# A change to a kernel

A Trainium2 kernel in Tile. Each change is traced through the code before it is run; then its result is given, and at the end why.

## The inputs

From the reference program:

~~~python
D_MODEL = 1024
BATCH = 1
SEQ = 2048
DEPTH = 1
DEC_BATCH = 8
DEC_SEQ = 8
PAST_LEN = 4096
PAGE_SIZE = 128
HEAD_DIM = 64
D_ATTN = D_MODEL // 2
D_RWKV = D_MODEL - D_ATTN
N_HEADS = D_ATTN // HEAD_DIM
N_KV_HEADS = 2
GQA_GROUP = N_HEADS // N_KV_HEADS
D_KV = N_KV_HEADS * HEAD_DIM
WINDOW = 128
BLOCK = 128
ROPE_THETA = 10000.0
RWKV_HEADS = D_RWKV // HEAD_DIM
D_DECAY_LORA = 32
D_A_LORA = 32
D_GATE_LORA = 96
D_SHIFT = 3 * D_RWKV + D_DECAY_LORA + D_A_LORA + D_GATE_LORA
D_IN = D_ATTN + 2 * D_KV + D_SHIFT
D_FF = 2816
CONV_W = 3
RMS_EPS = 1e-6
GN_EPS = 64e-5
NEG_INF = -1e30
kernel_name = "hymba_swa_sink_rwkv7_convffn_step"
_drawn_inputs = setup_inputs
def setup_inputs(seed: int = 0) -> dict:
    key = jax.random.key(seed)
    ks = jax.random.split(key, 32)
    nrm = lambda i, shape, s: jax.random.normal(ks[i], shape, jnp.float32) * s
    unif = lambda i, shape, lo, hi: jax.random.uniform(ks[i], shape, jnp.float32, lo, hi)
    L = DEPTH
    return {
        "x_prompt": nrm(0, (BATCH, SEQ, D_MODEL), 1.0),
        "x_sample": nrm(1, (DEC_BATCH, DEC_SEQ, D_MODEL), 1.0),
        "cache_k_win": nrm(2, (L, DEC_BATCH, WINDOW, N_KV_HEADS, HEAD_DIM), 1.0),
        "cache_v_win": nrm(3, (L, DEC_BATCH, WINDOW, N_KV_HEADS, HEAD_DIM), 1.0),
        "state_shift": nrm(4, (L, DEC_BATCH, D_SHIFT), 1.0),
        "state_wkv": nrm(5, (L, DEC_BATCH, RWKV_HEADS, HEAD_DIM, HEAD_DIM), 0.3),
        "state_conv": nrm(6, (L, DEC_BATCH, CONV_W - 1, D_FF), 1.0),
        "g_pre_mix": 1.0 + nrm(7, (L, D_MODEL), 0.05),
        "w_in": nrm(8, (L, D_MODEL, D_IN), D_MODEL ** -0.5),
        "attn_sinks": nrm(9, (L, N_HEADS), 0.5),
        "mu_shift": unif(10, (L, D_SHIFT), 0.0, 1.0),
        "w0": unif(11, (L, D_RWKV), -1.5, 1.5),
        "w_decay_up": nrm(12, (L, D_DECAY_LORA, D_RWKV), 0.1),
        "a0": nrm(13, (L, D_RWKV), 0.1),
        "w_a_up": nrm(14, (L, D_A_LORA, D_RWKV), 0.1),
        "w_g_up": nrm(15, (L, D_GATE_LORA, D_RWKV), D_GATE_LORA ** -0.5),
        "k_k": 0.85 + nrm(16, (L, D_RWKV), 0.05),
        "k_a": 1.0 + nrm(17, (L, D_RWKV), 0.05),
        "r_k": nrm(18, (L, RWKV_HEADS, HEAD_DIM), 0.1),
        "gn_w": 1.0 + nrm(19, (L, D_RWKV), 0.05),
        "gn_b": nrm(20, (L, D_RWKV), 0.01),
        "w_out": nrm(21, (L, D_MODEL, D_MODEL), D_MODEL ** -0.5),
        "g_post_mix": 1.0 + nrm(22, (L, D_MODEL), 0.05),
        "g_pre_ffn": 1.0 + nrm(23, (L, D_MODEL), 0.05),
        "w_ffn_in": nrm(24, (L, D_MODEL, 2 * D_FF), D_MODEL ** -0.5),
        "conv_w": nrm(25, (L, CONV_W, D_FF), CONV_W ** -0.5),
        "conv_b": nrm(26, (L, D_FF), 0.01),
        "w_ffn_out": nrm(27, (L, D_FF, D_MODEL), D_FF ** -0.5),
        "g_post_ffn": 1.0 + nrm(28, (L, D_MODEL), 0.05),
    }
def setup_inputs(seed=0):
    import zlib
    import numpy as np
    out = dict(_drawn_inputs(seed))
    spreads = {}
    factors = {'attn_sinks': 8.0, 'k_k': 4.585, 'gn_b': 7.68, 'conv_b': 8.0}
    for name, (base, spread) in spreads.items():
        noise = np.random.default_rng([zlib.crc32(name.encode()), seed]).standard_normal(out[name].shape)
        drawn = base * np.exp(spread * noise) if base else spread * noise
        out[name] = __import__('jax').numpy.asarray(drawn.astype(out[name].dtype))
    for name, factor in factors.items():
        out[name] = (out[name] * factor).astype(out[name].dtype)
    return out
~~~

## The kernel

This version passes the check below. Parts that the changes do not touch are left out, as marked.

~~~python
import math
from contextlib import ExitStack
import numpy as np
import concourse.bass as bass
import concourse.tile as tile
from concourse import mybir
F32 = mybir.dt.float32
F32R = mybir.dt.float32r
I32 = mybir.dt.int32
AF = mybir.ActivationFunctionType
ALU = mybir.AluOpType
AX = mybir.AxisListType
PSUM = bass.MemoryType.PSUM
DRAM = bass.MemoryType.DRAM
D = 1024
KT = 8
HD = 64
NH = 8
WIN = 128
DB = 8
DS = 8
NS = DB * DS
FF = 2816
NF = FF // 128
DSH = 1696
RMS_EPS = 1e-6
GN_EPS = 64e-5
T = 256
CH = 64
NC_ = T // CH
TW = T + NS
NB = T // 128
CDEC = math.exp(-0.5)
NEG = -1e30
UW, GT, GW = 288, 512, 512 + NS
XB, WB, WA, WC, XT = 11, 3, 2, 5, 6
V_MU, V_W0, V_A0, V_KK, V_KA, V_RK, V_GW, V_GB, V_GPRE = 0, 14, 18, 22, 26, 30, 34, 38, 42
NV = 50
def newton(v, out, src, scale, eps, tmp):
    x, t = tmp
    v.tensor_scalar(out=x, in0=src, scalar1=scale, scalar2=eps, op0=ALU.mult, op1=ALU.add)
    v.tensor_scalar(out=out.bitcast(I32), in0=x.bitcast(I32), scalar1=1, scalar2=None, op0=ALU.arith_shift_right)
    v.tensor_scalar(out=out.bitcast(I32), in0=out.bitcast(I32), scalar1=-1.0, scalar2=float(0x5F3759DF), op0=ALU.mult, op1=ALU.add)
    for _ in range(3):
        v.tensor_tensor(out=t, in0=out, in1=out, op=ALU.mult)
        v.scalar_tensor_tensor(out=t, in0=t, scalar=-0.5, in1=x, op0=ALU.mult, op1=ALU.mult)
        v.scalar_tensor_tensor(out=out, in0=t, scalar=1.5, in1=out, op0=ALU.add, op1=ALU.mult)
def rsqrt(nc, pool, out, src, scale, eps, n, p, tag="nr"):
    newton(nc.vector, out, src, scale, eps, [pool.tile([128, 8], F32, tag=tag, name=f"nr{i}", bufs=2)[:p, :n] for i in range(2)])
def groups(seq):
    return [(t0, min(GT, seq - t0) + (NS if t0 + GT >= seq else 0), t0 + GT >= seq) for t0 in range(0, seq, GT)]
def units(n):
    m = (n + UW - 1) // UW
    return [(i * (n // m), n // m) for i in range(m)]
class Seg:
    BUFS = {"k": 4}
    SHARED = {"v", "bv", "e", "arbk"}
    def __init__(self, c0, n, nb, nl, cl, sfx, scanm, prev, nxt):
        self.c0, self.n, self.nb, self.nl, self.cl, self.sfx = c0, n, nb, nl, cl, sfx
        self.scanm, self.prev, self.next = scanm, prev, nxt
class TagPools:
    def __init__(self, pools):
        self.pools = pools
    def tile(self, shape, dt, tag, **kw):
        return self.pools[tag].tile(shape, dt, tag=tag, **kw)
class Pools:
    EARLY = {"k", "r", "e1", "h", "ls0", "ls1", "cosT", "sinT", "dg", "rb", "e"}
    MID = {"q", "kx", "vt", "s", "pT", "sm"}
    def __init__(self, *pools):
        self.pools = pools
    def tile(self, shape, dt, tag, **kw):
        late, mid, early = self.pools
        return (early if tag in self.EARLY else mid if tag in self.MID else late).tile(shape, dt, tag=tag, **kw)
class Mixer:
    def __init__(self, tc, nc, a, seq, oT, pools):
        self.tc, self.nc, self.a, self.seq, self.oT = tc, nc, a, seq, oT
        self.cp, self.sp, self.pp, self.pa, self.dp = pools
        self.mp = self.sp
        self.gps = ExitStack()
        self.gp = self.gps.enter_context(tc.tile_pool(name="gp", bufs=2))
        self.banks = {}
        self.k_prev = None
        self.v_prev = None
        self.consts()
    def t2(self, name, w=512, p=128, dt=F32, tag="t2", bufs=None):
        t = self.sp.tile([128, w], dt, tag=tag, name=name, **({"bufs": bufs} if bufs else {}))
        return t if p == 128 else t[:p]
    def b4(self, shape, name, tag):
        return self.sp.tile(shape, F32, tag=tag, name=name, bufs={"G": 4, "s": 2, "Gs": 1, "st": 4}[tag])
    def ps(self, name, tag="wk"):
        tag = self.banks.get(tag, tag)
        pool = self.pa if tag == "at" else self.pp
        return pool.tile([128, 512], F32, tag=tag, name=name, bufs={"gm": 2, "in": 1, "at": 2, "wk": 2, "py": 1}[tag])
    def mixed(self, t0, n):
        g = min(t0 // GT, len(self.oT) - 1)
        return self.oT[g][:, :, t0 - GT * g:t0 - GT * g + n]
    def rsqrt(self, out, src, scale, eps, n, p=128, tag="nr"):
        rsqrt(self.nc, self.sp, out, src, scale, eps, n, p, tag)
    def consts(self):
        nc, cp, a = self.nc, self.cp, self.a
        for n, shape in (("vec", [128, NV]), ("ident", [128, 128]), ("ones", [128, 128])):
            t = cp.tile(shape, F32, name=n)
            nc.scalar.dma_start(out=t, in_=a[n])
            setattr(self, n, t)
        v = nc.vector
        vec = self.vec
        self.omu = cp.tile([128, 14], F32, name="omu")
        v.tensor_scalar(out=self.omu, in0=vec[:, V_MU:V_MU + 14], scalar1=-1.0, scalar2=1.0, op0=ALU.mult, op1=ALU.add)
        self.hw0 = cp.tile([128, 4], F32, name="hw0")
        v.tensor_scalar(out=self.hw0, in0=vec[:, V_W0:V_W0 + 4], scalar1=0.5, scalar2=None, op0=ALU.mult)
        self.ha0 = cp.tile([128, 4], F32, name="ha0")
        v.tensor_scalar(out=self.ha0, in0=vec[:, V_A0:V_A0 + 4], scalar1=0.5, scalar2=None, op0=ALU.mult)
        self.hkk = cp.tile([128, 4], F32, name="hkk")
        v.tensor_scalar(out=self.hkk, in0=vec[:, V_KK:V_KK + 4], scalar1=0.5, scalar2=None, op0=ALU.mult)
        self.hka = cp.tile([128, 4], F32, name="hka")
        v.tensor_scalar(out=self.hka, in0=vec[:, V_KA:V_KA + 4], scalar1=0.5, scalar2=None, op0=ALU.mult)
        self.oka = cp.tile([128, 4], F32, name="oka")
        v.tensor_scalar(out=self.oka, in0=vec[:, V_KA:V_KA + 4], scalar1=-0.5, scalar2=1.0, op0=ALU.mult, op1=ALU.add)
        self.scanm = cp.tile([128, TW], F32, name="scanm")
        nc.gpsimd.memset(self.scanm, 1.0)
        nc.gpsimd.memset(self.scanm[:, 0:T].rearrange("p (c t) -> p c t", t=CH)[:, :, 0:1], 0.0)
        nc.gpsimd.memset(self.scanm[:, T:TW].rearrange("p (c t) -> p c t", t=DS)[:, :, 0:1], 0.0)
        self.carry = cp.tile([128, 14, 1], F32, name="carry")
        nc.gpsimd.memset(self.carry, 0.0)
        self.nshift = cp.tile([128, 14, 8], F32, name="nshift")
        nc.gpsimd.memset(self.nshift, 0.0)
        self.S = []
        for i in range(2):
            s = cp.tile([128, 4, 128], F32, name=f"S{i}")
            nc.vector.memset(s, 0.0)
            self.S.append(s)
        self.si = 0
    def more_consts(self):
        nc, cp, a = self.nc, self.cp, self.a
        for n, shape in (("sel", [128, 32]), ("blockones", [128, 128]),
                         ("wkmask", [128, 128]), ("amask", [128, 256]), ("sink", [128, 8]), ("g_up", [96, 512]),
                         ("smask", [128, 128]), ("samask", [128, 160]), ("ssink", [128, 2]), ("sshift", [128, 14, 8])):
            t = cp.tile(shape, F32, name=n)
            nc.sync.dma_start(out=t, in_=a[n])
            setattr(self, n, t)
    def stacks(self):
# ... lines 142 to 147 left out
        for j in range(2):
            w = cp.tile([96, 512], F32R, name=f"lw{j}")
# ... lines 150 to 156 left out
        self.sel2 = cp.tile([40, 512], F32R, name="sel2")
        self.d2 = cp.tile([40, TW], F32R, name="d2")
# ... lines 159 to 162 left out
    def stack(self, t, s, j):
        nc = self.nc
        x = self.sp.tile([96, s.n], F32R, tag=f"ls{j}" + s.sfx, name="ls", bufs=1)
        q, o = slice(32 * j, 32 * j + 32), slice(32 - 32 * j, 64 - 32 * j)
        nc.scalar.copy(out=x[q], in_=t[q])
        nc.vector.tensor_copy(out=x[64:96], in_=t[q])
        nc.vector.tensor_tensor(out=x[o], in0=t[q], in1=x[q].bitcast(F32), op=ALU.subtract)
        return x
    def vcol(self, base, i, p=128):
        return self.vec[:p, base + i:base + i + 1]
    def prep_x(self, t0, n, c0):
        nc, sp, a = self.nc, self.sp, self.a
        xhi, xlo = self.xhi, self.xlo
        nt = (n + 127) // 128
        ss = sp.tile([128, 4], F32, tag="ss", name="ss", bufs=2)
# ... lines 178 to 184 left out
        rs = sp.tile([128, 4], F32, tag="rs", name="rs", bufs=2)
        self.rsqrt(rs[:w, :nt], ss[:w, :nt], 1.0 / D, RMS_EPS, nt, w)
        pb = self.ps("rb_ps", "in")
        for i in range(nt):
            dg = sp.tile([128, 128], F32, tag="dg", name="dg", bufs=1)
            nc.vector.tensor_scalar(out=dg[:w, :w], in0=self.ident[:w, :w], scalar1=rs[:w, i:i + 1], scalar2=None, op0=ALU.mult)
            nc.tensor.matmul(pb[:, i * 128:i * 128 + w], self.ones[:w, :], dg[:w, :w], start=True, stop=True)
        rb = self.t2("rb", w=T, tag="rb", bufs=1)
# ... lines 193 to 200 left out
    def gemm(self, src, m):
# ... lines 202 to 205 left out
        for k0 in (0, KT // 2):
            w = gp.tile([128, KT // 2, 128], F32, tag="w", name="w", bufs=6)
            nc.sync.dma_start(out=w[:, :, :m], in_=src[:, k0:k0 + KT // 2, :])
            wh = gp.tile([128, KT // 2, 128], F32R, tag="wh", name="wh", bufs=6)
            nc.scalar.copy(out=wh[:, :, :m], in_=w[:, :, :m])
            wl = gp.tile([128, KT // 2, 128], F32R, tag="wl", name="wl", bufs=6)
# ... lines 212 to 222 left out
    def f(self, s, tag, name, bufs):
        own = s.sfx and tag not in Seg.SHARED
        return self.sp.tile([128, s.n], F32, tag=tag + s.sfx if own else tag, name=name + s.sfx, bufs=Seg.BUFS.get(tag, 1) if own else bufs)
    def shift(self, i, pss, tag, bufs):
        nc, sp = self.nc, self.sp
        outs = []
        m = pss[0].shape[0]
        for s, ps in zip(self.segs, pss):
            r3 = lambda t: t.rearrange("p (b l) -> p b l", l=s.nl)
            out = self.f(s, tag, tag, bufs)
            h = sp.tile([128, s.nb, s.nl + 1], F32, tag="h" + s.sfx, name="h", bufs=2)[:m]
# ... lines 234 to 242 left out
    def rwkv_inputs(self):
        nc, a, v = self.nc, self.a, self.nc.vector
        segs = self.segs
        lo = self.shift(12, self.gemm(a["w_l"][:, :, 0:64], 64), "e", 6)
# ... lines 247 to 250 left out
        for s, t in zip(segs, sg):
# ... lines 252 to 254 left out
            s.EC = self.sp.tile([128, s.n // s.cl, 4], F32, tag="ec" + s.sfx, name="ec", bufs=2)
# ... lines 256 to 276 left out
    def pair_inputs(self, s, p, k, r, vt):
        nc, sp, v = self.nc, self.sp, self.nc.vector
# ... lines 279 to 290 left out
        e1 = sp.tile([128, n // s.cl, s.cl + 1], F32, tag="e1" + s.sfx, name="e1", bufs=2)
# ... lines 292 to 295 left out
        ar = sp.tile([128, n // 64, 128], F32, tag="arbk", name="ar", bufs=16)
        bk = sp.tile([128, n // 64, 128], F32, tag="arbk", name="bk", bufs=16)
# ... lines 298 to 316 left out
    def scores(self, G, ars, bks, mask):
        nc = self.nc
        pe, po = self.ps("sc_e"), self.ps("sc_o")
        for p in range(4):
            nc.tensor.matmul(pe[:, 128 * p:128 * p + 128], bks[p][0:64], ars[p][0:64], start=True, stop=True)
            nc.tensor.matmul(po[:, 128 * p:128 * p + 128], bks[p][64:128], ars[p][64:128], start=True, stop=True)
        m = mask.unsqueeze(1).to_broadcast([128, 4, 128])
        Gv = G.rearrange("p (q e) t -> p e q t", e=2)
        for i, ps in enumerate((pe, po)):
            nc.vector.tensor_tensor(out=Gv[:, i], in0=ps.rearrange("p (q t) -> p q t", t=128), in1=m, op=ALU.mult)
        return G
    def invert(self, Gs):
        nc, sp, v = self.nc, self.sp, self.nc.vector
        n = len(Gs)
        nb = n * 16
        dg = self.dp.tile([128, 1024], F32, tag="dg", name="dgr")
# ... lines 333 to 338 left out
        gb = sp.tile([128, 32, 32], F32, tag="iv", name="gb", bufs=2)
        nc.sync.dma_start(out=gb[:nb], in_=dg[:nb, :].rearrange("q (s t) -> q s t", t=32))
        tt = sp.tile([128, 32, 32], F32, tag="iv", name="tt", bufs=2)
        tmp = sp.tile([128, 256], F32, tag="ivt", name="tmp", bufs=1)
# ... lines 343 to 353 left out
        dx = self.dp.tile([128, 1024], F32, tag="dx", name="dxr")
        nc.sync.dma_start(out=dx[:nb, :], in_=xx[:nb].rearrange("q s t -> q (s t)"))
        dt = self.dp.tile([128, 1024], F32, tag="dt", name="dtr")
        nc.scalar.dma_start(out=dt[:nb, :], in_=tt[:nb].rearrange("q s t -> q (s t)"))
        for c, G in enumerate(Gs):
# ... lines 359 to 362 left out
            zt = sp.tile([64, 256], F32, tag="zt", name="zt", bufs=2)
# ... lines 364 to 374 left out
    def bk_tok(self, bks, name):
        nc = self.nc
        ps = self.ps("bkt")
        for p in range(4):
            nc.tensor.transpose(ps[:, 128 * p:128 * p + 128], bks[p], self.ident)
        t = self.t2(name, tag="bkt", bufs=2)
        nc.scalar.copy(out=t, in_=ps)
        return t
# ... lines 383 to 398 left out
    def outputs(self, py, G, uv, state):
        nc = self.nc
        hq = [slice(64 * h, 64 * h + 64) for h in range(NH)]
        for p in range(4):
            for i, (l, r) in enumerate(state(p)):
                nc.tensor.matmul(py[:, 128 * p:128 * p + 128], l, r, start=p == 0 and i == 0, stop=False)
        for h in range(NH):
            nc.tensor.matmul(py[:, hq[h]], G[:, h, 64:128], uv[:, hq[h]], start=False, stop=h == NH - 1)
    def chain(self, s, Gs):
        nc, sp, v = self.nc, self.sp, self.nc.vector
        AR, BK, V, EC = s.AR, s.BK, s.V, s.EC
        hh = [slice(0, 64), slice(64, 128)]
# ... lines 411 to 414 left out
        for c in range(NC_):
# ... lines 416 to 429 left out
            se = sp.tile([128, 4, 64], F32, tag="se", name="se", bufs=1)
# ... lines 431 to 441 left out
                py = self.ps("py", "py")
# ... lines 443 to 446 left out
    def groupnorm(self, y, w=128):
        nc, sp, v = self.nc, self.sp, self.nc.vector
        y3 = y[:w].rearrange("q (h d) -> q h d", d=HD)
        st = sp.tile([128, 8], F32, tag="st", name="st", bufs=4)[:w]
# ... lines 451 to 455 left out
        var = sp.tile([128, 8], F32, tag="st", name="var", bufs=4)[:w]
        v.tensor_reduce(out=var, in_=sq.rearrange("q (h d) -> q h d", d=HD), op=ALU.add, axis=AX.X)
        rs = sp.tile([128, 8], F32, tag="st", name="rsg", bufs=4)[:w]
        self.rsqrt(rs, var, 1.0 / HD, GN_EPS, 8, w, "nrg")
        v.tensor_tensor(out=y3, in0=y3, in1=rs.unsqueeze(2).to_broadcast([w, 8, HD]), op=ALU.mult)
    def finish(self, ys, s, t0):
        nc, v = self.nc, self.nc.vector
        n, BV, sg = s.n, s.BV, s.sg
        for p in range(0, 4, 2):
            pt, pg = self.ps("pt", "wk"), self.ps("pg", "wk")
            o = self.t2("fin", tag="rhs", bufs=2)
            o3, pt3, pg3 = [t.rearrange("q (j t) -> q j t", t=256)[:, :, 0:n] for t in (o, pt, pg)]
            for j in range(2):
                nc.tensor.matmul(pg3[:, j], self.g_up[:, 128 * (p + j):128 * (p + j) + 128], sg[0:96], start=True, stop=True)
            for j in range(2):
                for i, y in enumerate(ys):
                    w = min(128, n - 128 * i)
                    nc.tensor.transpose(pt3[:, j, 128 * i:128 * i + w], y[:w, 128 * (p + j):128 * (p + j) + 128], self.ident[:w, :w])
            for j in range(2):
                nc.scalar.activation(out=o3[:, j], in_=pt3[:, j], func=AF.Identity, scale=self.vcol(V_GW, p + j), bias=self.vcol(V_GB, p + j))
                nc.gpsimd.tensor_tensor(out=o3[:, j], in0=o3[:, j], in1=BV[p + j], op=ALU.add)
            v.tensor_tensor(out=o3, in0=o3, in1=pg3, op=ALU.mult)
            nc.sync.dma_start(out=self.mixed(t0, n)[4 + p:6 + p].rearrange("j q t -> q j t"), in_=o3)
    def qkv(self, g):
        nc, sp, a, v = self.nc, self.sp, self.a, self.nc.vector
        segs = self.segs
        for s in segs:
            c = self.seq if s.sfx else T * g
            s.tabs = [self.f(s, x, x, 1) for x in ("cosT", "sinT")]
            for t, x in zip(s.tabs, ("cosT", "sinT")):
                nc.scalar.dma_start(out=t, in_=a[x][:, c:c + s.n])
            s.q = sp.tile([128, 4, s.n], F32, tag="q" + s.sfx, name="q", bufs=1)
            s.kx = self.f(s, "kx", "kx", 2)
        for i in range(5):
            for s, ps in zip(segs, self.gemm(a["w_all"][12 + i], 128)):
                dst = s.q[:, i] if i < 4 else s.kx
                raw, sw = self.f(s, "e", "qraw", 6), self.f(s, "e", "qsw", 6)
                nc.scalar.copy(out=raw, in_=ps)
                for j in range(4):
                    o = 32 * (j ^ 1)
                    (nc.sync, nc.scalar)[j % 2].dma_start(out=sw[32 * j:32 * j + 32], in_=raw[o:o + 32])
                v.tensor_tensor(out=dst, in0=raw, in1=s.tabs[0], op=ALU.mult)
                v.tensor_tensor(out=sw, in0=sw, in1=s.tabs[1], op=ALU.mult)
                v.tensor_tensor(out=dst, in0=dst, in1=sw, op=ALU.add)
        for s, ps in zip(segs, self.gemm(a["w_all"][17], 128)):
            vraw = self.f(s, "e", "vraw", 6)
            nc.scalar.copy(out=vraw, in_=ps)
            w = min(s.n, 128)
            s.vts = sp.tile([w, s.n // w, 128], F32, tag="vt" + s.sfx, name="vts", bufs=1 if s.sfx else 2)
            pv = self.ps("pvt", "at")
            for i in range(s.n // w):
                nc.tensor.transpose(pv[:w, 128 * i:128 * i + 128], vraw[:, w * i:w * i + w], self.ident)
            nc.scalar.copy(out=s.vts, in_=pv[:w, 0:128 * (s.n // w)].rearrange("p (i d) -> p i d", d=128))
    def softmax(self, s, w, sink, nh, kw):
        nc, sp, v = self.nc, self.sp, self.nc.vector
        small = lambda n: sp.tile([128, 8], F32, tag="sm", name=n, bufs=10)[:w, :nh]
# ... lines 512 to 523 left out
    def attend(self, g, s):
        nc, sp, v = self.nc, self.sp, self.nc.vector
# ... lines 526 to 554 left out
        def values(i, kv, sk):
# ... lines 556 to 558 left out
            for kb in range(len(vs)):
                pt = self.ps("ppt", "at")
                for gi in range(4):
                    nc.tensor.transpose(pt[:, 128 * gi:128 * gi + 128], sk[:, gi, 128 * kb:128 * kb + 128], self.ident)
                pT = self.t2("pT", tag="pT", bufs=2)
                nc.scalar.copy(out=pT, in_=pt)
                nc.tensor.matmul(po[0][64 * kv:64 * kv + 64, :], vs[kb][:, 64 * kv:64 * kv + 64], pT, start=kb == 0, stop=kb == len(vs) - 1)
            if kv == 1:
                o = self.t2("ao", tag="pT", bufs=2)
                nc.scalar.copy(out=o, in_=po[0])
                nc.sync.dma_start(out=self.mixed(T * g + 128 * i, 128)[0:4].rearrange("j p t -> p j t"),
                                  in_=o.rearrange("p (j t) -> p j t", t=128))
# ... lines 571 to 578 left out
    def sample_attend(self, sg):
        nc, sp, a, v = self.nc, self.sp, self.a, self.nc.vector
# ... lines 581 to 584 left out
        qs = sp.tile([128, DB, 4, DS], F32, tag="bkt", name="qs", bufs=2)
# ... lines 586 to 588 left out
        for hb in range(2):
            s = sp.tile([128, 2, 192], F32, tag="rhs", name="ssc", bufs=2)
# ... lines 591 to 618 left out
        nc.sync.dma_start(out=self.mixed(self.seq, NS)[0:4].rearrange("j p t -> p j t"),
                          in_=o.rearrange("p (j t) -> p j t", t=NS))
    def sample_rwkv(self, s):
        nc, sp, a, v = self.nc, self.sp, self.a, self.nc.vector
        hh = [slice(0, 64), slice(64, 128)]
        SAR, SBK, V, SEC = [t[:, 0, :] for t in s.AR], [t[:, 0, :] for t in s.BK], s.V, s.EC
        G = s.G
        pv = self.ps("svt")
        for p in range(4):
            nc.tensor.transpose(pv[:64, 128 * p:128 * p + 128], V[p], self.ident)
        uv = self.t2("uvs", tag="bkt", bufs=2)
        nc.scalar.copy(out=uv[64:128], in_=pv[0:64])
        bkt = self.bk_tok(SBK, "bkts")
        bm = self.t2("bm", tag="bm", bufs=1).rearrange("q (b t) -> q b t", t=64)
        nc.scalar.dma_start(out=bm, in_=a["bmask"])
        sts = []
        for p in range(4):
            st = self.b4([128, DB, 128], "st0", "st")
            nc.gpsimd.memset(st, 0.0)
            for q in hh:
                nc.sync.dma_start(out=st[q, :, q], in_=a["s0T"][p, q])
            sts.append(st)
        def masked(x):
            def state(p):
                am = sp.tile([128, DB, 64], F32, tag="rhs", name="am", bufs=2)
                nc.gpsimd.tensor_tensor(out=am, in0=SAR[p][:, x:x + 64].unsqueeze(1).to_broadcast([128, DB, 64]), in1=bm, op=ALU.mult)
                return [(am[:, b, :], sts[p][:, b, :]) for b in range(DB)]
            return state
        self.solve(G, uv, masked(0))
        py = self.ps("spy", "py")
        self.outputs(py[0:64], G, uv, masked(64))
        y = self.t2("ysm", tag="y", bufs=1)
        nc.scalar.copy(out=y[0:64], in_=py[0:64])
        rm = sp.tile([128, DB], F32, tag="rm", name="rm", bufs=1)
        nc.scalar.dma_start(out=rm, in_=a["rowm2"])
        for p in range(4):
            um = self.b4([128, DB, 128], "um", "Gs")
            nc.gpsimd.tensor_tensor(out=um, in0=uv[:, 128 * p:128 * p + 128].unsqueeze(1).to_broadcast([128, DB, 128]),
                            in1=rm.unsqueeze(2).to_broadcast([128, DB, 128]), op=ALU.mult)
            st = sts[p]
            sn = sp.tile([128, DB, 64], F32, tag="rhs", name="sn", bufs=2)
            for hb in range(2):
                pS = self.ps("spS")
                nc.tensor.matmul(pS, bkt[:, 128 * p:128 * p + 128], um[:, 4 * hb:4 * hb + 4].rearrange("q b d -> q (b d)"),
                                 start=True, stop=True)
                p4 = pS.rearrange("q (b d) -> q b d", d=128)
                for q in hh:
                    v.tensor_tensor(out=sn[q, 4 * hb:4 * hb + 4], in0=p4[q, :, q], in1=st[q, 4 * hb:4 * hb + 4, q], op=ALU.add)
            nc.gpsimd.tensor_tensor(out=sn, in0=sn, in1=SEC[:, :, p].unsqueeze(2).to_broadcast([128, DB, 64]), op=ALU.mult)
            nc.sync.dma_start(out=a["o_wkv_s"][p], in_=sn)
        self.groupnorm(y, NS)
        self.finish([y], s, self.seq)
    def sample_place(self, on):
        self.sp, self.banks = (self.tp, {"wk": "gm", "py": "in", "at": "gm"}) if on else (self.mp, {})
    def sample_scores(self, sm):
        self.tp = self.gps.enter_context(self.tc.tile_pool(name="tp", bufs=1, reuse_waits="tile", side="right"))
        self.sample_place(True)
        sm.G = self.b4([128, NH, 128], "Gs", "Gs")
        self.scores(sm.G, [t[:, 0, :] for t in sm.AR], [t[:, 0, :] for t in sm.BK], self.smask)
        self.sample_place(False)
    def sample(self, sm):
# ... lines 680 to 685 left out
        ks = self.sp.tile([NS, 128], F32, tag="bm", name="ks", bufs=1)
# ... lines 687 to 693 left out
    def start(self, g, sample):
        gp = self.gp
        pr = Seg(0, T, 1, T, CH, "", self.scanm[:, 0:T], self.carry, self.carry)
        sm = Seg(T, NS, DB, DS, DS, "_s", self.scanm[:, T:TW], self.sshift if sample else None, self.nshift)
        self.segs = [pr, sm] if sample else [pr]
        self.xhi = gp.tile([128, KT, TW], F32R, tag="xhi", name="xhi", bufs=1)
        self.xlo = gp.tile([128, KT, TW], F32R, tag="xlo", name="xlo", bufs=1)
        self.prep_x(T * g, T, 0)
        if sample:
            self.prep_x(self.seq, NS, T)
# ... lines 704 to 730 left out
def y_rows(y, c):
    return y[64 * (c % 2):64 * (c % 2) + 64]
def mix_phase(tc, nc, a, seq, oT):
    with tc.tile_pool(name="cp", bufs=1) as cp, tc.tile_pool(name="sp", bufs=2) as sp, tc.tile_pool(name="mp", bufs=2) as mp, \
            tc.tile_pool(name="ep", bufs=2) as ep, tc.tile_pool(name="pp", bufs=2, space=PSUM) as pp, \
            tc.tile_pool(name="pa", bufs=2, space=PSUM) as pa, \
            tc.tile_pool(name="dp", bufs=2, space=DRAM) as dp:
# ... lines 738 to 746 left out
class FFN:
    def __init__(self, tc, nc, a, seq, oT, x2, xn, pools):
        self.tc, self.nc, self.a, self.seq, self.oT, self.x2, self.xn = tc, nc, a, seq, oT, x2, xn
        self.cp, self.sp, self.pp, self.pa = pools
        self.turn, self.bank, self.early = 0, False, True
        cp = self.cp
        self.ones = cp.tile([128, 128], F32, name="fones")
        nc.scalar.dma_start(out=self.ones, in_=a["ones"])
        self.gT = cp.tile([128, 3 * KT], F32, name="gT")
        nc.scalar.dma_start(out=self.gT, in_=a["gT"])
        self.cw = cp.tile([128, NF, 4], F32, name="cw")
        nc.scalar.dma_start(out=self.cw, in_=a["cw"])
        self.sconv = cp.tile([128, NF, DB, 2], F32, name="sconv")
        nc.scalar.dma_start(out=self.sconv, in_=a["sconv"])
        self.nconv = cp.tile([128, NF, DB, 2], F32, name="nconv")
        self.zcar = cp.tile([128, NF, 2], F32, name="zcar")
        nc.gpsimd.memset(self.zcar, 0.0)
    def ps(self, name, z=False):
        if z:
            return self.pp.tile([128, 512], F32, tag="z", name=name, bufs=4)
        self.bank = not self.bank
        pool, tag = (self.pa, "oa") if self.early or self.bank else (self.pp, "ob")
        return pool.tile([128, 512], F32, tag=tag, name=name, bufs=2)
    def t(self, tag, bufs, w, dt=F32, width=UW):
        return self.sp.tile([128, width], dt, tag=tag, name=tag, bufs=bufs)[:, :w]
    def weights(self, src):
        nc = self.nc
        w = self.t("w", WB, D, F32, D)
        nc.sync.dma_start(out=w, in_=src)
        self.turn += 1
        i = not self.early and self.turn % (WA + WC) >= WA
        wh, wl = [self.t(x + "ab"[i], (WA, WC)[i], D, F32R, D) for x in ("wh", "wl")]
        self.parts(wh, wl, w, nc.gpsimd)
        return wh, wl
    def parts(self, hi, lo, src, eng):
        self.nc.scalar.copy(out=hi, in_=src)
        eng.tensor_tensor(out=lo, in0=src, in1=hi.bitcast(F32), op=ALU.subtract)
    def square(self, acc, x, first):
        nc = self.nc
        if first:
            nc.scalar.activation(out=acc, in_=x, func=AF.Square)
        else:
            sq = self.t("sq", 2, x.shape[1])
            nc.scalar.activation(out=sq, in_=x, func=AF.Square)
            nc.gpsimd.tensor_tensor(out=acc, in0=acc, in1=sq, op=ALU.add)
    def rms(self, acc, w):
        v = self.nc.vector
        ps = self.ps("ms")[:, :w]
        self.nc.tensor.matmul(ps, self.ones, acc, start=True, stop=True)
        r = self.t("rb", 2, w)
        newton(v, r, ps, 1.0 / D, RMS_EPS, [self.t("nr", 2, w) for _ in range(2)])
        return r
    def mixed(self, t0, o, w, tag=("mx", KT, UW)):
        oT = self.oT[t0 // GT]
        t0 += o
        nc, a, v = self.nc, self.a, self.nc.vector
        hi, lo, m, st = [], [], [], {}
        def load():
            for k in range(KT):
                r = self.t("r", 3, w)
                nc.sync.dma_start(out=r, in_=oT[k, :, o:o + w])
                hi.append(self.t("oh", KT, w, F32R)), lo.append(self.t("ol", KT, w, F32R))
                self.parts(hi[k], lo[k], r, v)
        def product(c):
            wh, wl = self.weights(a["w_out"][c])
            ps = self.ps("mx")[:, :w]
            for i, (u, x) in enumerate(((wh, hi), (wh, lo), (wl, hi))):
                for k in range(KT):
                    nc.tensor.matmul(ps, u[:, 128 * k:128 * k + 128], x[k], start=i == 0 and k == 0, stop=i == 2 and k == KT - 1)
            m.append(self.t(tag[0], tag[1], w, F32, tag[2]))
            nc.scalar.copy(out=m[c], in_=ps)
            if c == 0:
                st["s"] = self.t("sa", 3, w)
            self.square(st["s"], m[c], c == 0)
        def norm():
            st["r"] = self.rms(st["s"], w)
        def residual(c0):
            if c0 == 0:
                st["s"] = self.t("sa", 3, w)
            for c in range(c0, c0 + KT // 2):
                x = self.t("xt", XT, w)
                nc.sync.dma_start(out=x, in_=a["xT"][:, c, t0:t0 + w])
                v.scalar_tensor_tensor(out=m[c], in0=m[c], scalar=self.gT[:, c:c + 1], in1=st["r"], op0=ALU.mult, op1=ALU.mult)
                v.tensor_tensor(out=m[c], in0=m[c], in1=x, op=ALU.add)
                nc.scalar.dma_start(out=self.x2[c, :, t0:t0 + w], in_=m[c])
                self.square(st["s"], m[c], c == 0)
        def store(c0):
            for c in range(c0, c0 + KT // 2):
                x = self.t("xt", XT, w)
                v.scalar_tensor_tensor(out=x, in0=m[c], scalar=self.gT[:, KT + c:KT + c + 1], in1=st["r"], op0=ALU.mult, op1=ALU.mult)
                nc.scalar.dma_start(out=self.xn[c, :, t0:t0 + w], in_=x)
        at = lambda f, c: lambda: f(c)
        two = lambda c: [product(c + i) for i in range(2)]
        rest = lambda: None
        return [load] + [at(two, c) for c in range(0, KT, 2)] + [rest, norm, at(residual, 0), at(residual, KT // 2), rest, norm,
                                                                 at(store, 0), at(store, KT // 2)]
    def load(self, t0, n, sample):
        nc, v = self.nc, self.nc.vector
        np_ = n - (NS if sample else 0)
        nblk = (n + 511) // 512
        blks = [(i * (n // nblk), n // nblk) for i in range(nblk)]
        xhi, xlo = [], []
        for k in range(KT):
            hi, lo = [self.t(x, XB, n, F32R, GW) for x in ("xhi", "xlo")]
            for o, w in units(n):
                r = self.t("r", 3, w)
                nc.sync.dma_start(out=r, in_=self.xn[k, :, t0 + o:t0 + o + w])
                self.parts(hi[:, o:o + w], lo[:, o:o + w], r, v)
            xhi.append(hi), xlo.append(lo)
        return t0, n, np_, blks, xhi, xlo, sample
    def project(self, grp, accs, fc, hid):
        nc, v = self.nc, self.nc.vector
        w2 = [self.weights(self.a["w2"][f]) for f in range(fc, fc + 2)]
        for o, w in grp[3]:
            for c in range(KT):
                q = slice(128 * c, 128 * c + 128)
                ps = self.ps("pf")[:, :w]
                for j in range(2):
                    (hh, hl), (wh, wl) = hid[j], w2[j]
                    nc.tensor.matmul(ps, wh[:, q], hh[:, o:o + w], start=j == 0, stop=False)
                    nc.tensor.matmul(ps, wh[:, q], hl[:, o:o + w], start=False, stop=False)
                    nc.tensor.matmul(ps, wl[:, q], hh[:, o:o + w], start=False, stop=j == 1)
                acc = accs[c][:, o:o + w]
                if fc == 0:
                    v.tensor_copy(out=acc, in_=ps)
                else:
                    v.tensor_tensor(out=acc, in0=acc, in1=ps, op=ALU.add)
            if fc == NF - 2:
                self.steps[0:0] = self.close(accs, grp[0], o, w, grp[-1])
                while grp[-1] and self.steps:
                    self.step()
    def close(self, accs, t0, o, w, last):
        nc, a, v = self.nc, self.a, self.nc.vector
        us = [slice(o + p, o + p + m) for p, m in units(w)]
        tag, bufs = ("ol", KT) if last else ("r", 3)
        todo = [(c, u) for c in range(KT) for u in us]
        xs, rs = [], []
        def load():
            c, u = todo[len(xs)]
            xs.append(self.t(tag, bufs, u.stop - u.start))
            nc.sync.dma_start(out=xs[-1], in_=self.x2[c, :, t0 + u.start:t0 + u.stop])
        if last:
            for _ in todo:
                load()
        ss = [self.t("sa", 3, u.stop - u.start) for u in us]
        for u, s in zip(us, ss):
            for c in range(KT):
                self.square(s, accs[c][:, u], c == 0)
        def norm():
            rs.extend(self.rms(s, s.shape[1]) for s in ss)
        def residual():
            for j, (c, u) in enumerate(todo):
                while len(xs) < min(j + bufs, len(todo)):
                    load()
                y = self.t("xt", XT, u.stop - u.start)
                v.scalar_tensor_tensor(out=y, in0=accs[c][:, u], scalar=self.gT[:, 2 * KT + c:2 * KT + c + 1], in1=rs[us.index(u)],
                                       op0=ALU.mult, op1=ALU.mult)
                (v if last and j % 2 == 0 else nc.gpsimd).tensor_tensor(out=y, in0=y, in1=xs[j], op=ALU.add)
                nc.scalar.dma_start(out=a["y"][c, :, t0 + u.start:t0 + u.stop], in_=y)
        return [norm, residual]
    def run(self, groups):
        a = self.a
        self.steps = []
        todo = None
        steps = lambda t0, n, _: [s for o, w in units(n) for s in self.mixed(t0, o, w)]
        t0, n, _ = groups[0]
        first = [s for i, (o, w) in enumerate(units(n)) for s in self.mixed(t0, o, w, ("acc", KT, GW) if i else ("mx", KT, UW))]
        m = len(first) // 2
        for i in range(m + 5):
            for j in (i, m + i - 5):
                if i < m if j == i else j >= m:
                    first[j]()
        self.early = False
        nxt = self.load(*groups[0])
        for gi in range(len(groups)):
            grp = nxt
            t0, n, np_, blks, xhi, xlo, sample = grp
            self.steps += steps(*groups[gi + 1]) if gi + 1 < len(groups) else []
            accs = None
            for fc in range(0, NF, 2):
                hid = []
                for f in range(fc, fc + 2):
                    hid.append(self.hidden(f, xhi, xlo, n, np_, blks, sample))
                    self.step()
                if todo:
                    self.project(*todo)
                    if fc:
                        self.step()
                if accs is None:
                    accs = [self.t("acc", KT, n, F32, GW) for _ in range(KT)]
                todo = (grp, accs, fc, hid)
            if gi + 1 < len(groups):
                nxt = self.load(*groups[gi + 1])
        self.project(*todo)
    def step(self):
        if self.steps:
            self.steps.pop(0)()
    def hidden(self, f, xhi, xlo, n, np_, blks, sample):
        nc, sp, a, v = self.nc, self.sp, self.a, self.nc.vector
        pss = []
        for g in range(2):
            wh, wl = self.weights(a["w1"][f, g])
            out = []
            for o, w in blks:
                ps = self.ps("pz", True)
                for k in range(KT):
# ... lines 953 to 955 left out
                    nc.tensor.matmul(ps[:, :w], wl[:, c], xhi[k][:, o:o + w], start=False, stop=k == KT - 1)
                out.append(ps)
            pss.append(out)
        cw = lambda j: self.cw[:, f, j:j + 1]
        z = sp.tile([128, 580], F32, tag="zz", name="zz", bufs=2)
        c = sp.tile([128, GW], F32, tag="c", name="c", bufs=2)
        nc.gpsimd.tensor_copy(out=z[:, 0:2], in_=self.zcar[:, f, :])
        zs = None
        if sample:
            zs = sp.tile([128, DB, DS + 2], F32, tag="zs", name="zs", bufs=2)
            nc.gpsimd.tensor_copy(out=zs[:, :, 0:2], in_=self.sconv[:, f])
        for ps, (o, w) in zip(pss[0], blks):
            m = min(w, np_ - o)
            nc.scalar.copy(out=z[:, 2 + o:2 + o + m], in_=ps[:, :m])
# ... lines 970 to 983 left out
        hh = sp.tile([128, GW], F32R, tag="hh", name="hh", bufs=4)
        hl = sp.tile([128, GW], F32R, tag="hl", name="hl", bufs=4)
# ... lines 986 to 988 left out
    def finish(self):
        self.nc.scalar.dma_start(out=self.a["o_conv"], in_=self.zcar)
        self.nc.scalar.dma_start(out=self.a["o_conv_s"], in_=self.nconv)
def ffn_phase(tc, nc, a, seq, oT, x2, xn):
    with ExitStack() as st:
        pool = lambda name, **kw: st.enter_context(tc.tile_pool(name=name, bufs=1, reuse_waits="tile", **kw))
        cp, pp, pa = pool("cp2"), pool("pp2", space=PSUM), pool("pa2", space=PSUM)
        tags = [["xhi", "xlo", "hh", "hl", "zz", "c", "whb", "wlb", "zs"], ["mx", "sa", "sq"], ["r", "oh", "ol", "w", "wha", "wla"],
                ["rb", "nr", "xt", "acc"]]
        m = FFN(tc, nc, a, seq, oT, x2, xn, (cp, TagPools({t: p for i, ts in enumerate(tags) for p in [pool(f"f{i}")] for t in ts}), pp, pa))
        m.run(groups(seq))
        m.finish()
def layout(inp):
    f = lambda x: np.ascontiguousarray(x, dtype=np.float32)
    o = {}
    xp, xs = np.asarray(inp["x_prompt"])[0], np.asarray(inp["x_sample"]).reshape(NS, D)
    seq = xp.shape[0]
    x = np.concatenate([xp, xs], 0)
# ... lines 1007 to 1020 left out
    def shift_tiles(v):
        v = np.asarray(v, np.float32).reshape(-1, DSH)
        out = np.zeros((14, 128, v.shape[0]), np.float32)
        for p in range(4):
            out[p] = v[:, 512 + 128 * p:640 + 128 * p].T
            out[4 + p] = v[:, 128 * p:128 * p + 128].T
            out[8 + p] = v[:, 1024 + 128 * p:1152 + 128 * p].T
        out[12, :64] = v[:, 1536:1600].T
        out[13, :96] = v[:, 1600:].T
        return out
# ... lines 1031 to 1039 left out
    o["ssink"] = f(np.tile(np.repeat(sink.reshape(2, 4).T, DS, axis=0), (4, 1)))
# ... lines 1041 to 1060 left out
def constants(seq):
# ... lines 1062 to 1091 left out
    pos = np.concatenate([np.arange(seq), np.tile(4096 + np.arange(DS), DB)]).astype(np.float32)
    ang = inv[:, None] * pos[None]
    cos, sin = np.cos(ang), np.sin(ang)
    o["cosT"] = np.ascontiguousarray(np.tile(cos, (4, 1)), dtype=np.float32)
    o["sinT"] = np.ascontiguousarray(np.concatenate([-sin, sin, -sin, sin], 0), dtype=np.float32)
    return o
def out_shapes(seq):
    return {"y": (KT, 128, seq + NS), "o_k": (128, 128), "o_v": (128, 128), "o_shift": (128, 14), "o_wkv": (128, 4, 64),
            "o_conv": (128, NF, 2), "o_k_s": (DB, WIN, 128), "o_v_s": (DB, WIN, 128), "o_shift_s": (128, 14, DB),
            "o_wkv_s": (4, 128, DB, HD), "o_conv_s": (128, NF, DB, 2)}
# ... lines 1102 to 1104 left out
    def unshift(t):
        t = t.transpose(1, 0, 2)
        rows = [t[4 + p] for p in range(4)] + [t[p] for p in range(4)] + [t[8 + p] for p in range(4)] + [t[12, :64], t[13, :96]]
        return np.concatenate(rows, 0).T
# ... lines 1109 to 1122 left out
def program(tc, nc, a, seq):
    with tc.tile_pool(name="xd", bufs=1, space=DRAM) as xd:
        gs = groups(seq)
        oT = [xd.tile([KT, 128, n], F32, name=f"oT{i}") for i, (_, n, _) in enumerate(gs)]
        x2 = xd.tile([KT, 128, seq + NS], F32, name="x2d")
        xn = xd.tile([KT, 128, seq + NS], F32, name="xnd")
        mix_phase(tc, nc, a, seq, oT)
        ffn_phase(tc, nc, a, seq, oT, x2, xn)
def kernel(**inputs):
    import concourse.bacc as bacc
    from concourse.bass_utils import run_bass_kernel_spmd
    arrays, seq = layout(inputs)
    nc = bacc.Bacc("TRN2", target_bir_lowering=False, num_devices=1, dynamic_dma_scratch_size=1024)
    a = {n: nc.dram_tensor("in_" + n, x.shape, mybir.dt.from_np(x.dtype), kind="ExternalInput").ap() for n, x in arrays.items()}
    for n, shape in out_shapes(seq).items():
        a[n] = nc.dram_tensor("out_" + n, shape, F32, kind="ExternalOutput").ap()
    with tile.TileContext(nc) as tc:
        program(tc, nc, a, seq)
    r = run_bass_kernel_spmd(nc, [{"in_" + n: x for n, x in arrays.items()}], core_ids=[0]).results[0]
    return assemble({n: r["out_" + n] for n in out_shapes(seq)}, inputs, seq)
~~~

## The check

Each version is built for the chip and then run in the instruction-level simulator with its race detector on. The run must end, and the outputs must be finite and agree with the reference within bounds. A version can fail by a data race, a semaphore race, a deadlock, NaN or inf, wrong values, a read of memory that it has not written, or a refusal by the build. The simulator fills memory that was never written with NaN and refuses most reads of bytes that still belong to an earlier tile. Tile gives a tile its slot at its first write; tiles of one tag take their slots in the order in which the code first writes them, while other ready work may be reordered; a deadlock over slots is found when the kernel is built. The race detector takes semaphore waits and drains, with what follows from them, as order. Queue order serves between TensorE's matmuls and transposes, except in the row-tile case below; on another engine it does not order a compute instruction's write after an earlier compute instruction's read, whatever the distance. It also counts as data races, when nothing orders them, two engines on one PSUM bank and 32-partition quadrant, reads included; two matmuls from different row tiles of one tiling mode into one bank and quadrant; and two Pool instructions in which different Q7 cores both read or both write the same 16 partitions, the cores being counted from each operand's start partition. A wait on an engine's compute instruction covers its earlier compute instructions. Most reads of SBUF or PSUM bytes last written under another tensor's name are refused, padding included.

## Change 1, to the kernel above

~~~diff
--- before.py
+++ after.py
@@ -32,8 +32,8 @@
 NB = T // 128
 CDEC = math.exp(-0.5)
 NEG = -1e30
-UW, GT, GW = 288, 512, 512 + NS
-XB, WB, WA, WC, XT = 11, 3, 2, 5, 6
+UW, GW = 310, 620
+XB, WB, WA, WC, XT = 10, 2, 2, 5, 4
 V_MU, V_W0, V_A0, V_KK, V_KA, V_RK, V_GW, V_GB, V_GPRE = 0, 14, 18, 22, 26, 30, 34, 38, 42
 NV = 50
 def newton(v, out, src, scale, eps, tmp):
@@ -48,7 +48,11 @@
 def rsqrt(nc, pool, out, src, scale, eps, n, p, tag="nr"):
     newton(nc.vector, out, src, scale, eps, [pool.tile([128, 8], F32, tag=tag, name=f"nr{i}", bufs=2)[:p, :n] for i in range(2)])
 def groups(seq):
-    return [(t0, min(GT, seq - t0) + (NS if t0 + GT >= seq else 0), t0 + GT >= seq) for t0 in range(0, seq, GT)]
+    n = seq + NS
+    m = (n - T + GW - 1) // GW
+    w = ((n - T + m - 1) // m + 3) // 4 * 4
+    cuts = [0] + [min(T + i * w, n) for i in range(m + 1)]
+    return [(t0, t1 - t0, t1 == n) for t0, t1 in zip(cuts, cuts[1:])]
 def units(n):
     m = (n + UW - 1) // UW
     return [(i * (n // m), n // m) for i in range(m)]
@@ -91,9 +95,13 @@
         tag = self.banks.get(tag, tag)
         pool = self.pa if tag == "at" else self.pp
         return pool.tile([128, 512], F32, tag=tag, name=name, bufs={"gm": 2, "in": 1, "at": 2, "wk": 2, "py": 1}[tag])
-    def mixed(self, t0, n):
-        g = min(t0 // GT, len(self.oT) - 1)
-        return self.oT[g][:, :, t0 - GT * g:t0 - GT * g + n]
+    def store(self, src, t0, c0):
+        n = src.shape[2]
+        for oT, (g0, m, _) in zip(self.oT, groups(self.seq)):
+            lo, hi = max(t0, g0), min(t0 + n, g0 + m)
+            if lo < hi:
+                self.nc.sync.dma_start(out=oT[c0:c0 + src.shape[1], :, lo - g0:hi - g0].rearrange("c p t -> p c t"),
+                                       in_=src[:, :, lo - t0:hi - t0])
     def rsqrt(self, out, src, scale, eps, n, p=128, tag="nr"):
         rsqrt(self.nc, self.sp, out, src, scale, eps, n, p, tag)
     def consts(self):
@@ -475,7 +483,7 @@
                 nc.scalar.activation(out=o3[:, j], in_=pt3[:, j], func=AF.Identity, scale=self.vcol(V_GW, p + j), bias=self.vcol(V_GB, p + j))
                 nc.gpsimd.tensor_tensor(out=o3[:, j], in0=o3[:, j], in1=BV[p + j], op=ALU.add)
             v.tensor_tensor(out=o3, in0=o3, in1=pg3, op=ALU.mult)
-            nc.sync.dma_start(out=self.mixed(t0, n)[4 + p:6 + p].rearrange("j q t -> q j t"), in_=o3)
+            self.store(o3, t0, 4 + p)
     def qkv(self, g):
         nc, sp, a, v = self.nc, self.sp, self.a, self.nc.vector
         segs = self.segs
@@ -566,8 +574,7 @@
             if kv == 1:
                 o = self.t2("ao", tag="pT", bufs=2)
                 nc.scalar.copy(out=o, in_=po[0])
-                nc.sync.dma_start(out=self.mixed(T * g + 128 * i, 128)[0:4].rearrange("j p t -> p j t"),
-                                  in_=o.rearrange("p (j t) -> p j t", t=128))
+                self.store(o.rearrange("p (j t) -> p j t", t=128), T * g + 128 * i, 0)
         last = None
         for i in range(NB):
             for kv in range(2):
@@ -616,8 +623,7 @@
                     nc.tensor.matmul(po[q_, 32 * b:32 * b + 32], vc[:, 4 * hb + b, q_], pT[:, 32 * b:32 * b + 32], start=False, stop=b == 3)
             nc.scalar.copy(out=o.rearrange("p (g b l) -> p b g l", g=4, l=DS)[:, 4 * hb:4 * hb + 4],
                            in_=po[:, 0:128].rearrange("p (b g l) -> p b g l", g=4, l=DS))
-        nc.sync.dma_start(out=self.mixed(self.seq, NS)[0:4].rearrange("j p t -> p j t"),
-                          in_=o.rearrange("p (j t) -> p j t", t=NS))
+        self.store(o.rearrange("p (j t) -> p j t", t=NS), self.seq, 0)
     def sample_rwkv(self, s):
         nc, sp, a, v = self.nc, self.sp, self.a, self.nc.vector
         hh = [slice(0, 64), slice(64, 128)]
@@ -771,10 +777,10 @@
         return self.sp.tile([128, width], dt, tag=tag, name=tag, bufs=bufs)[:, :w]
     def weights(self, src):
         nc = self.nc
-        w = self.t("w", WB, D, F32, D)
-        nc.sync.dma_start(out=w, in_=src)
         self.turn += 1
         i = not self.early and self.turn % (WA + WC) >= WA
+        w = self.t("w" if self.early or self.turn % 2 else "wb", WB, D, F32, D)
+        nc.sync.dma_start(out=w, in_=src)
         wh, wl = [self.t(x + "ab"[i], (WA, WC)[i], D, F32R, D) for x in ("wh", "wl")]
         self.parts(wh, wl, w, nc.gpsimd)
         return wh, wl
@@ -796,8 +802,7 @@
         r = self.t("rb", 2, w)
         newton(v, r, ps, 1.0 / D, RMS_EPS, [self.t("nr", 2, w) for _ in range(2)])
         return r
-    def mixed(self, t0, o, w, tag=("mx", KT, UW)):
-        oT = self.oT[t0 // GT]
+    def mixed(self, oT, t0, o, w):
         t0 += o
         nc, a, v = self.nc, self.a, self.nc.vector
         hi, lo, m, st = [], [], [], {}
@@ -813,7 +818,7 @@
             for i, (u, x) in enumerate(((wh, hi), (wh, lo), (wl, hi))):
                 for k in range(KT):
                     nc.tensor.matmul(ps, u[:, 128 * k:128 * k + 128], x[k], start=i == 0 and k == 0, stop=i == 2 and k == KT - 1)
-            m.append(self.t(tag[0], tag[1], w, F32, tag[2]))
+            m.append(self.t("mx", KT, w))
             nc.scalar.copy(out=m[c], in_=ps)
             if c == 0:
                 st["s"] = self.t("sa", 3, w)
@@ -824,7 +829,7 @@
             if c0 == 0:
                 st["s"] = self.t("sa", 3, w)
             for c in range(c0, c0 + KT // 2):
-                x = self.t("xt", XT, w)
+                x = self.t("r", 3, w)
                 nc.sync.dma_start(out=x, in_=a["xT"][:, c, t0:t0 + w])
                 v.scalar_tensor_tensor(out=m[c], in0=m[c], scalar=self.gT[:, c:c + 1], in1=st["r"], op0=ALU.mult, op1=ALU.mult)
                 v.tensor_tensor(out=m[c], in0=m[c], in1=x, op=ALU.add)
@@ -832,9 +837,8 @@
                 self.square(st["s"], m[c], c == 0)
         def store(c0):
             for c in range(c0, c0 + KT // 2):
-                x = self.t("xt", XT, w)
-                v.scalar_tensor_tensor(out=x, in0=m[c], scalar=self.gT[:, KT + c:KT + c + 1], in1=st["r"], op0=ALU.mult, op1=ALU.mult)
-                nc.scalar.dma_start(out=self.xn[c, :, t0:t0 + w], in_=x)
+                v.scalar_tensor_tensor(out=m[c], in0=m[c], scalar=self.gT[:, KT + c:KT + c + 1], in1=st["r"], op0=ALU.mult, op1=ALU.mult)
+                nc.scalar.dma_start(out=self.xn[c, :, t0:t0 + w], in_=m[c])
         at = lambda f, c: lambda: f(c)
         two = lambda c: [product(c + i) for i in range(2)]
         rest = lambda: None
@@ -857,6 +861,7 @@
     def project(self, grp, accs, fc, hid):
         nc, v = self.nc, self.nc.vector
         w2 = [self.weights(self.a["w2"][f]) for f in range(fc, fc + 2)]
+        ends = []
         for o, w in grp[3]:
             for c in range(KT):
                 q = slice(128 * c, 128 * c + 128)
@@ -872,9 +877,12 @@
                 else:
                     v.tensor_tensor(out=acc, in0=acc, in1=ps, op=ALU.add)
             if fc == NF - 2:
-                self.steps[0:0] = self.close(accs, grp[0], o, w, grp[-1])
-                while grp[-1] and self.steps:
-                    self.step()
+                ends.append(self.close(accs, grp[0], o, w, grp[-1]))
+                if grp[-1]:
+                    self.steps += ends.pop()
+                    while self.steps:
+                        self.step()
+        self.steps[0:0] = [f for p in zip(*ends) for f in p]
     def close(self, accs, t0, o, w, last):
         nc, a, v = self.nc, self.a, self.nc.vector
         us = [slice(o + p, o + p + m) for p, m in units(w)]
@@ -908,20 +916,15 @@
         a = self.a
         self.steps = []
         todo = None
-        steps = lambda t0, n, _: [s for o, w in units(n) for s in self.mixed(t0, o, w)]
-        t0, n, _ = groups[0]
-        first = [s for i, (o, w) in enumerate(units(n)) for s in self.mixed(t0, o, w, ("acc", KT, GW) if i else ("mx", KT, UW))]
-        m = len(first) // 2
-        for i in range(m + 5):
-            for j in (i, m + i - 5):
-                if i < m if j == i else j >= m:
-                    first[j]()
+        steps = lambda gi: [s for o, w in units(groups[gi][1]) for s in self.mixed(self.oT[gi], groups[gi][0], o, w)]
+        for s in steps(0):
+            s()
         self.early = False
         nxt = self.load(*groups[0])
         for gi in range(len(groups)):
             grp = nxt
             t0, n, np_, blks, xhi, xlo, sample = grp
-            self.steps += steps(*groups[gi + 1]) if gi + 1 < len(groups) else []
+            self.steps += steps(gi + 1) if gi + 1 < len(groups) else []
             accs = None
             for fc in range(0, NF, 2):
                 hid = []
@@ -931,6 +934,9 @@
                 if todo:
                     self.project(*todo)
                     if fc:
+                        self.step()
+                    elif len(self.steps) and len(todo[0][3]) > 1:
+                        self.step()
                         self.step()
                 if accs is None:
                     accs = [self.t("acc", KT, n, F32, GW) for _ in range(KT)]
@@ -957,7 +963,7 @@
                 out.append(ps)
             pss.append(out)
         cw = lambda j: self.cw[:, f, j:j + 1]
-        z = sp.tile([128, 580], F32, tag="zz", name="zz", bufs=2)
+        z = sp.tile([128, GW + 4], F32, tag="zz", name="zz", bufs=2)
         c = sp.tile([128, GW], F32, tag="c", name="c", bufs=2)
         nc.gpsimd.tensor_copy(out=z[:, 0:2], in_=self.zcar[:, f, :])
         zs = None
@@ -994,7 +1000,7 @@
         pool = lambda name, **kw: st.enter_context(tc.tile_pool(name=name, bufs=1, reuse_waits="tile", **kw))
         cp, pp, pa = pool("cp2"), pool("pp2", space=PSUM), pool("pa2", space=PSUM)
         tags = [["xhi", "xlo", "hh", "hl", "zz", "c", "whb", "wlb", "zs"], ["mx", "sa", "sq"], ["r", "oh", "ol", "w", "wha", "wla"],
-                ["rb", "nr", "xt", "acc"]]
+                ["nr", "rb"], ["acc", "xt", "wb"]]
         m = FFN(tc, nc, a, seq, oT, x2, xn, (cp, TagPools({t: p for i, ts in enumerate(tags) for p in [pool(f"f{i}")] for t in ts}), pp, pa))
         m.run(groups(seq))
         m.finish()
~~~

### Trace

**Step 1. The hunks in order.**
- Constants: `GT` goes, `UW, GW = 310, 620`; `XB` 10, `WB` 2, `XT` 4. Widths and slot counts of the FFN tags change.
- `groups`: unequal cuts, which feed the `oT` shapes and all FFN ranges.
- `Mixer.mixed` becomes `Mixer.store`, which may split a DMA over two `oT` tiles. It has three callers: `finish`, `attend`, `sample_attend`.
- `weights`: raw weights alternate between `w` and `wb` once `early` is false.
- `FFN.mixed`: takes `oT`; `m` is always `mx`; `x` is in `r`; `store` works in place in `m[c]`.
- `project`: gathers the closes in `ends` and interleaves them.
- `run`: a plain first pass, `steps(gi)`, and two extra steps in an `elif`.
- `hidden`: `zz` is `GW + 4` wide. `ffn_phase`: pool f3 splits into f3 and f4.

**Step 2. Cuts.** n = 2112. m = (1856 + 619)//620 = 3. w = (1858//3 + 3)//4*4 = 622//4*4 = 620. The cuts are 0, 256, 876, 1496, min(2116, 2112) = 2112. The groups are (0,256,F), (256,620,F), (876,620,F), (1496,616,T). `units` gives 256; 310+310; 310+310; 308+308, with nothing dropped. `load` gives blocks of 256; 310,310; 310,310; 308,308. Every FFN matmul is at most 310 columns, inside one bank. `np_` is 552 for the last group, so the second block has m = min(308, 552-308) = 244 and leaves exactly the 64 sample columns.

**Step 3. Does `store` write every byte of `oT` that FFN reads?** `program` builds four tiles from the same `groups`, so `zip` pairs four with four. First trip of `finish`: 0..256 goes wholly to tile 0. Chunk 768..1024 meets tile 1 over 768..876 (target 512..620, source 0..108) and tile 2 over 876..1024 (target 0..148, source 108..256). Chunk 1280..1536 splits at 1496. In `attend` the block 768..896 splits into 108 and 20 columns. The sample, 2048..2112, lands at 552..616 of tile 3. Rows are `c0:c0 + src.shape[1]`: 4 from 0, or 2 from 4 and 6. The source keeps partitions in dim 0, as the Trainium skill's SBUF page requires. All 2112 columns and eight rows are covered once. The left-out lines may hold other uses of `GT` or `mixed`; the printed lines show none remaining.

**Step 4. Is `xn` always written in the code before `load` reads it?** One unit of `mixed` has 1 + 4 + 8 = 13 steps. Group 0 runs whole in `for s in steps(0)`. During group 0, 26 steps for group 1 wait; calls are 2 at fc=0 and 3 at each of ten later trips: 32. During group 1 the queue has 26 plus `[norm, residual]` = 28, against 32 (the `elif` fails, since `todo[0][3]` has one block). During group 2 there are 26 + 4 = 30; the `elif` gives two more calls, 34. So every store precedes the `load`, and the queue is empty when the next group starts.

**Step 5. Can `acc`, with 8 slots, be first written before the old `acc` is read out?** Group 2: at fc=0 the two hiddens take `load` and `two(0)`. `project` for group 1 then puts norm0, norm1, residual0, residual1 in front, and the `elif` runs both norms. At fc=2 the hiddens run residual0 and residual1, and only then does `project(..., fc=0)` write the new `acc`. Group 1: norm and residual run at fc=2's two hiddens, again before. Group 3 goes as group 2. Closed by `self.steps[0:0] = [f for p in zip(*ends) for f in p]`.

**Step 6. The slots of `sa`, `rb`, `r`.** At the group 1 close, the mixed unit holds one `sa` from product 0, and the two closes take two more: three of three. The next is wanted in `residual(0)`, after norm0 and norm1 have read theirs. `rb`: norm0 and norm1 take both slots; no mixed norm has run in that group yet, and the next one comes after residual0 and residual1. `r`: close's residual loads three ahead, and the fourth waits for the add of j=0, which precedes it. The mixed residual uses one `r` per c and ends with it. In the last group `self.steps += ends.pop()` runs norm and residual per block, so block 1's eight `ol` loads wait only for residual adds already issued. No wait points at later code.

**Step 7. `mx` in place.** `residual` sends `m[c]` to `x2` on the scalar queue, and `square` reads it; `store` later overwrites `m[c]`. Is the DMA's read ordered before the write? Issue order alone would not do it, but Tile tracks the WAR between these accesses of one tile and emits the wait. The `xn` DMA follows as a RAW. Unit 1's products reuse the `mx` slots after unit 0's `store`, traced earlier. The second step's `in1` is the new `st["r"]`, set by the second `norm`.

**Step 8. Weights.** `turn` rises first, as before, so a and b are chosen as before: residues 0,1 to `wha`, 2..6 to `whb`. `wb` is in f4 and untouched while `early`. Raw tiles live only until `parts`, so two slots suffice. `project` keeps two pairs alive, and the steps inside it for the last group are norm and residual only, with no `weights` call.

**Step 9. `xhi`, 10 slots.** Eight are live, two spare; `load` of k=2 waits for the old k=0, freed by the last hidden's matmuls, traced before. `z` PSUM: 2 weights × 2 blocks = 4 slots of 4; with oa 2 and ob 2 that is 8 banks.

**Step 10. Space, per partition, tiles rounded to 32 bytes (1240 to 1248, 2480 to 2496).**
- f0: 49920 + 19968 + 4992 + 4992 + 40960 + 640 = 121472.
- f1: 9984 + 3744 + 2496 = 16224.
- f2: 3744 + 19968 + 8192 + 16384 = 48288.
- f3: 4992. f4: 19968 + 4992 + 8192 = 33152.
- cp2: 512 + 96 + 352 + 1408 + 1408 + 192 = 3968.

The sum is 228096. The Trainium skill's SBUF page gives 224 KiB active, 229376; with the kernel's `dynamic_dma_scratch_size=1024` taken off, 228352 remain. At most 256 bytes are left. It fits on these numbers, though a further reserve of more than 256 bytes would break it.

**Step 11. Widths and tags.** `zz` needs 2 + 620 = 622 of 624. `c`, `hh` and `acc` need 620 of 620. Every tag used is in the five lists. The carry and sample lines of `hidden` are partly left out; both one-block and two-block groups already occurred with the same loops (512, and 288+288).

**Step 12. Weighing.** No printed line gives an unordered access, an unwritten read or a cyclic wait. The riskiest new accesses are the split stores, closed by `lo, hi = max(t0, g0), min(t0 + n, g0 + m)`, and the in-place `m[c]`, closed by Tile's WAR tracking. The main residual doubt is the margin of at most 256 bytes, a build refusal if any. The forecast is that it passes.

Verdict before the run: it passes the check (chance of passing: 75 in 100).

### Result

The version passed the check.

## Why change 1 passed

A near version deadlocked:

~~~text
DeadlockException: Deadlock detected!
Tile zs_31626 (needed by I-31627, InstTensorCopy from kernel.py::965) is waiting for a slot of tag 'zs' (without tag= or offset=, a tile's tag is its name) of pool 'f0' (bufs=2); all of that tag's slots are held by zs_31162, zs_31297.
Tile r_26699 (needed by I-26700, InstDMACopy from kernel.py::891) is waiting for a slot of tag 'r' (without tag= or offset=, a tile's tag is its name) of pool 'f2' (bufs=3); all of that tag's slots are held by r_26689, r_26691, r_26693.
[cut]
~~~

From that version to this one:

~~~diff
--- before.py
+++ after.py
@@ -862,4 +862,5 @@
         nc, v = self.nc, self.nc.vector
         w2 = [self.weights(self.a["w2"][f]) for f in range(fc, fc + 2)]
+        ends = []
         for o, w in grp[3]:
             for c in range(KT):
@@ -877,7 +878,10 @@
                     v.tensor_tensor(out=acc, in0=acc, in1=ps, op=ALU.add)
             if fc == NF - 2:
-                self.steps[0:0] = self.close(accs, grp[0], o, w, grp[-1])
-                while grp[-1] and self.steps:
-                    self.step()
+                ends.append(self.close(accs, grp[0], o, w, grp[-1]))
+                if grp[-1]:
+                    self.steps += ends.pop()
+                    while self.steps:
+                        self.step()
+        self.steps[0:0] = [f for p in zip(*ends) for f in p]
     def close(self, accs, t0, o, w, last):
         nc, a, v = self.nc, self.a, self.nc.vector
@@ -931,4 +935,7 @@
                     self.project(*todo)
                     if fc:
+                        self.step()
+                    elif len(self.steps) and len(todo[0][3]) > 1:
+                        self.step()
                         self.step()
                 if accs is None:
~~~

The risky place is the hand-over of the eight `acc` slots. `project(..., fc=0)` first writes the next group's `acc` before the step that follows it, so every `norm` of the old group, whose `ms` takes the same `oa`/`ob` banks as `pf`, must be issued earlier.

In the near version each block's close went to the front. Group 2, closing group 1, queued norm1, residual1, norm0, residual0. The fc=2 hiddens issued the first two; then `project` wanted `acc` slots that only residual0 frees. Likely its `pf` banks (`oa`/`ob`) stayed undrained, so norm0's later `ms` got none. The message fits: line 891 is close's `load`, and r_26699 comes after three loads and one y sequence. It waits for a fourth `r` slot while the j=0 add awaits `rs`. The zs wait looks like a consequence: ids 31162 and 31297 fit group 3's first hiddens. The printed part names no `acc`.

This version makes two edits: `[f for p in zip(*ends) for f in p]` gives norm0, norm1, residual0, residual1, and the `elif` spends two steps on the norms. The fc=2 hiddens then issue both residuals. By the same count, the new order without the `elif` leaves both residuals behind, while the `elif` with the old order issues all four in time: norm1 and residual1 at once, norm0 and residual0 at the fc=2 hiddens (neither was run). The rule is Tile's slot order, stated by the check.

On a chip. No chip run of this version is shown, and a pass in the simulator leaves that open.

The trace in hindsight. Step 5 decided it, and its trip count holds. Its closing line quotes the order alone; the `elif`, which the step also counts, gets both residuals issued before `project(..., fc=0)`. Recounted: 32, 32 and 34 step calls against 26, 28 and 30 queued, and 228096 bytes against 228352. Step 12 ranked the split stores and the in-place `m[c]` above this hand-over. The pass settles the 256-byte doubt for this build. Steps 3 and 11 leaned partly on left-out lines, and the trace says so.

To carry over. When deferred steps read tiles whose slots later code reuses, run the step queue by hand through each hand-over. Check that neither the last reader nor anything it waits for stands behind work that waits for the first write of the next tile of that tag, with one block and with two.
